# Attention stages and the overlapped output projection: later evacuation of the first head's output, earlier V scaling, a kept copy of one weight tile, and a new order of the tail products

A Trainium2 kernel in raw Bass, reviewed for correctness before it was run.

## The reference

~~~python
import math
import jax, jax.numpy as jnp
from jax import lax
import numpy as np
D_MODEL = 1024
BATCH = 1
SEQ = 512
DEPTH = 2
CONV_WIDTH = 3
A_WIDTH = D_MODEL // 2
A_HEADS = 8
B_WIDTH = D_MODEL // 2
POOL_WINDOWS = (2, 4, 8, 16)
N_POOL_GROUPS = len(POOL_WINDOWS)
POOL_GROUP = B_WIDTH // N_POOL_GROUPS
EVEN_IN = 3 * A_WIDTH + B_WIDTH
HEAD_DIM = 64
N_HEADS = D_MODEL // HEAD_DIM
DILATED_PAIRS = ((128, 1), (512, 4), (2048, 16))
N_REL_BUCKETS = 32
REL_MAX_DISTANCE = 2048
D_FF = 2816
EPS = 1e-6
MASK_VALUE = -1e30
N_EVEN = (DEPTH + 1) // 2
N_ODD = DEPTH // 2
kernel_name = "hybrid_conv_pool_dilated_attn_trunk"
def rmsnorm(x, g):
    x32 = x.astype(jnp.float32)
    y = x32 * lax.rsqrt(jnp.mean(x32 * x32, axis=-1, keepdims=True) + EPS)
    return (y * g.astype(jnp.float32)).astype(x.dtype)
def causal_dwconv3(x, w):
    S = x.shape[1]
    xp = jnp.pad(x, ((0, 0), (CONV_WIDTH - 1, 0), (0, 0)))
    y = xp[:, 0:S] * w[0]
    for i in range(1, CONV_WIDTH):
        y = y + xp[:, i:i + S] * w[i]
    return y
def causal_window_mean(p, k):
    S = p.shape[1]
    cs = jnp.cumsum(p, axis=1)
    cs_prev = jnp.pad(cs, ((0, 0), (k, 0), (0, 0)))[:, :S]
    cnt = jnp.minimum(jnp.arange(1, S + 1), k).astype(jnp.float32)[None, :, None]
    return (cs - cs_prev) / cnt
def t5_causal_bucket(dist):
    max_exact = N_REL_BUCKETS // 2
    d = jnp.maximum(dist, 1).astype(jnp.float32)
    large = max_exact + (jnp.log(d / max_exact) / math.log(REL_MAX_DISTANCE / max_exact)
                         * (N_REL_BUCKETS - max_exact)).astype(jnp.int32)
    large = jnp.minimum(large, N_REL_BUCKETS - 1)
    return jnp.where(dist < max_exact, dist, large)
def conv_pool_mixer(xn, w_in, conv_w, pool_w, pool_scale, w_out):
    B, S, _ = xn.shape
    proj = xn @ w_in
    h, gate_b, gate_c, pin = jnp.split(proj, [A_WIDTH, 2 * A_WIDTH, 3 * A_WIDTH], axis=-1)
    ya = gate_b * causal_dwconv3(gate_c * h, conv_w)
    p32 = pin.astype(jnp.float32).reshape(B, S, N_POOL_GROUPS, POOL_GROUP)
    pooled = jnp.stack([causal_window_mean(p32[:, :, g], k)
                        for g, k in enumerate(POOL_WINDOWS)], axis=2) - p32
    yb = jnp.einsum('bsgc,gcd->bsgd', pooled, pool_w.astype(jnp.float32))
    yb = (yb.reshape(B, S, B_WIDTH) * pool_scale.astype(jnp.float32)).astype(xn.dtype)
    return jnp.concatenate([ya, yb], axis=-1) @ w_out
def dilated_branch(q, k, v, rel_table, window, dil):
    B, S, H, E = q.shape
    n = window // dil
    QB = n
    L = S // dil
    nb = -(-L // QB)
    Lp = nb * QB
    def residues(t):
        return jnp.swapaxes(t.reshape(B, L, dil, H, E), 1, 2)
    qr = jnp.pad(residues(q), ((0, 0), (0, 0), (0, Lp - L), (0, 0), (0, 0)))
    kp = jnp.pad(residues(k), ((0, 0), (0, 0), (n, Lp - L), (0, 0), (0, 0)))
    vp = jnp.pad(residues(v), ((0, 0), (0, 0), (n, Lp - L), (0, 0), (0, 0)))
    def key_blocks(t):
        prev = t[:, :, :Lp].reshape(B, dil, nb, QB, H, E)
        cur = t[:, :, n:].reshape(B, dil, nb, QB, H, E)
        return jnp.concatenate([prev, cur], axis=3)
    qb = qr.reshape(B, dil, nb, QB, H, E)
    kb = key_blocks(kp)
    vb = key_blocks(vp)
    a = jnp.arange(QB)[:, None]
    c = jnp.arange(2 * QB)[None, :]
    rel = a + n - c
    key_pos = jnp.arange(nb)[:, None] * QB - n + jnp.arange(2 * QB)[None, :]
    valid = ((rel >= 0) & (rel <= n))[None] & (key_pos >= 0)[:, None, :]
    bias = rel_table.astype(jnp.float32)[t5_causal_bucket(jnp.clip(rel, 0, n) * dil)]
    bias = jnp.transpose(bias, (2, 0, 1))
    s = jnp.einsum('bdnqhe,bdnkhe->bdnhqk', qb, kb) * (HEAD_DIM ** -0.5) + bias
    s = jnp.where(valid[None, None, :, None], s, MASK_VALUE)
    m = jnp.max(s, axis=-1)
    p = jnp.exp(s - m[..., None])
    den = jnp.sum(p, axis=-1)
    m = jnp.swapaxes(m, 3, 4)
    den = jnp.swapaxes(den, 3, 4)
    o = jnp.einsum('bdnhqk,bdnkhe->bdnqhe', p, vb) / den[..., None]
    def from_blocks(t):
        rest = t.shape[5:]
        t = t.reshape((B, dil, Lp, H) + rest)[:, :, :L]
        return jnp.swapaxes(t, 1, 2).reshape((B, S, H) + rest)
    return from_blocks(o), from_blocks(m), from_blocks(den)
def dilated_attention(xn, w_qkv, g_q, g_k, w_o, rel_table):
    B, S, D = xn.shape
    qkv = (xn @ w_qkv).reshape(B, S, 3, N_HEADS, HEAD_DIM).astype(jnp.float32)
    q = rmsnorm(qkv[:, :, 0], g_q)
    k = rmsnorm(qkv[:, :, 1], g_k)
    v = qkv[:, :, 2]
    outs, maxes, dens = [], [], []
    for window, dil in DILATED_PAIRS:
        o, m, den = dilated_branch(q, k, v, rel_table, window, dil)
        outs.append(o)
        maxes.append(m)
        dens.append(den)
    outs = jnp.stack(outs)
    maxes = jnp.stack(maxes)
    dens = jnp.stack(dens)
    wts = dens * jnp.exp(maxes - jnp.max(maxes, axis=0, keepdims=True))
    o = jnp.sum(wts[..., None] * outs, axis=0) / jnp.sum(wts, axis=0)[..., None]
    return o.reshape(B, S, D).astype(xn.dtype) @ w_o
def conv_glu_ffn(xn, w_up, conv_w, conv_b, w_down):
    u = causal_dwconv3(xn @ w_up, conv_w) + conv_b
    gate, up = jnp.split(u, 2, axis=-1)
    return (jax.nn.silu(gate) * up) @ w_down
def setup_inputs(seed: int = 0) -> dict:
    key = jax.random.key(seed)
    ks = jax.random.split(key, 20)
    f32 = jnp.float32
    def nrm(k, shape, scale):
        return jax.random.normal(k, shape, f32) * scale
    return {
        "x": nrm(ks[0], (BATCH, SEQ, D_MODEL), 1.0),
        "rel_bias": nrm(ks[1], (N_REL_BUCKETS, N_HEADS), 0.5),
        "even_norm": 1.0 + nrm(ks[2], (N_EVEN, D_MODEL), 0.02),
        "even_w_in": nrm(ks[3], (N_EVEN, D_MODEL, EVEN_IN), D_MODEL ** -0.5),
        "even_conv_w": nrm(ks[4], (N_EVEN, CONV_WIDTH, A_WIDTH), CONV_WIDTH ** -0.5),
        "even_pool_w": nrm(ks[5], (N_EVEN, N_POOL_GROUPS, POOL_GROUP, POOL_GROUP), POOL_GROUP ** -0.5),
        "even_pool_scale": 1.0 + nrm(ks[6], (N_EVEN, B_WIDTH), 0.02),
        "even_w_out": nrm(ks[7], (N_EVEN, D_MODEL, D_MODEL), D_MODEL ** -0.5),
        "odd_norm": 1.0 + nrm(ks[8], (N_ODD, D_MODEL), 0.02),
        "odd_w_qkv": nrm(ks[9], (N_ODD, D_MODEL, 3 * D_MODEL), D_MODEL ** -0.5),
        "odd_q_norm": 1.0 + nrm(ks[10], (N_ODD, HEAD_DIM), 0.02),
        "odd_k_norm": 1.0 + nrm(ks[11], (N_ODD, HEAD_DIM), 0.02),
        "odd_w_o": nrm(ks[12], (N_ODD, D_MODEL, D_MODEL), D_MODEL ** -0.5),
        "ffn_norm": 1.0 + nrm(ks[13], (DEPTH, D_MODEL), 0.02),
        "ffn_w_up": nrm(ks[14], (DEPTH, D_MODEL, 2 * D_FF), D_MODEL ** -0.5),
        "ffn_conv_w": nrm(ks[15], (DEPTH, CONV_WIDTH, 2 * D_FF), CONV_WIDTH ** -0.5),
        "ffn_conv_b": nrm(ks[16], (DEPTH, 2 * D_FF), 0.02),
        "ffn_w_down": nrm(ks[17], (DEPTH, D_FF, D_MODEL), D_FF ** -0.5),
    }
def reference(x, rel_bias, even_norm, even_w_in, even_conv_w, even_pool_w, even_pool_scale,
              even_w_out, odd_norm, odd_w_qkv, odd_q_norm, odd_k_norm, odd_w_o,
              ffn_norm, ffn_w_up, ffn_conv_w, ffn_conv_b, ffn_w_down):
    for layer in range(DEPTH):
        i = layer // 2
        if layer % 2 == 0:
            x = x + conv_pool_mixer(rmsnorm(x, even_norm[i]), even_w_in[i], even_conv_w[i],
                                    even_pool_w[i], even_pool_scale[i], even_w_out[i])
        else:
            x = x + dilated_attention(rmsnorm(x, odd_norm[i]), odd_w_qkv[i], odd_q_norm[i],
                                      odd_k_norm[i], odd_w_o[i], rel_bias)
        x = x + conv_glu_ffn(rmsnorm(x, ffn_norm[layer]), ffn_w_up[layer], ffn_conv_w[layer],
                             ffn_conv_b[layer], ffn_w_down[layer])
    return x
_drawn_inputs = setup_inputs
def setup_inputs(seed=0):
    import zlib
    import numpy as np
    out = dict(_drawn_inputs(seed))
    spreads = {}
    factors = {'even_pool_scale': 5.192,
     'odd_norm': 8.0,
     'odd_q_norm': 8.0,
     'odd_k_norm': 8.0,
     'ffn_norm': 3.309,
     'ffn_conv_b': 3.44}
    for name, (base, spread) in spreads.items():
        noise = np.random.default_rng([zlib.crc32(name.encode()), seed]).standard_normal(out[name].shape)
        drawn = base * np.exp(spread * noise) if base else spread * noise
        out[name] = __import__('jax').numpy.asarray(drawn.astype(out[name].dtype))
    for name, factor in factors.items():
        out[name] = (out[name] * factor).astype(out[name].dtype)
    return out
~~~

## The kernel before

This version passed the check below.

Parts that the change does not touch are left out, as marked.

~~~python
from contextlib import ExitStack
import math
import numpy as np
import concourse.bass as bass
from concourse import mybir
F32 = mybir.dt.float32
F32R = mybir.dt.float32r
I32 = mybir.dt.int32
ALU = mybir.AluOpType
ACT = mybir.ActivationFunctionType
P = 128
SEQ = 512
D = 1024
KT = D // P
TB = SEQ // P
D_FF = 2816
FT = D_FF // P
A_WIDTH = D // 2
GROUPS = A_WIDTH // P
POOL_WINDOWS = (2, 4, 8, 16)
PAD = max(POOL_WINDOWS)
TAPS = 3
HEAD = 64
PAIRS = D // (2 * HEAD)
DILATED = ((128, 1), (512, 4), (2048, 16))
BUCKETS = 32
REL_MAX = 2048
EPS = 1e-6
MASKED = -1e30
NVEC = SEQ + 2 * P
RING = 4
SLOT = KT * P
DOWN_SPLIT = (6, 6, 5, 5)
assert sum(DOWN_SPLIT) == FT
U_IN = 0
U_OUT = U_IN + 4 * GROUPS
U_UP0 = U_OUT + KT
U_DOWN0 = U_UP0 + 2 * FT
U_QKV = U_DOWN0 + 4 * KT
U_WO = U_QKV + 4 * PAIRS
U_UP1 = U_WO + KT
U_DOWN1 = U_UP1 + 2 * FT
UNITS = U_DOWN1 + 4 * KT
assert all(u % RING == 0 for u in (U_OUT, U_UP0, U_DOWN0, U_QKV, U_WO, U_UP1, U_DOWN1, UNITS))
C_GAIN = 0
C_QK = C_GAIN + 4 * KT
C_CONVA = C_QK + 2
C_PSCALE = C_CONVA + TAPS * GROUPS
C_FFN = C_PSCALE + GROUPS
C_ONE = C_FFN + 2 * FT * 8
C_HEAD = C_ONE + 1
C_INV = C_HEAD + 2
C_IDENT = C_INV + GROUPS * PAD
NPAR = C_IDENT + P
MIX = 0
POOLED = 8
POOLW = 12
QT = 8
KTILE = 12
KREST = 8
VT = 10
PT = 16
VW = 4 * HEAD
SCORES = sum(P * (b + 1) for b in range(TB))
PACK = [(3, 0, 512), (2, 512, 384), (0, 896, 128), (1, 1024, 256)]
MAGIC = float(0x5F3759DF)
# ... lines 67 to 82 left out
class Steps:
    def __init__(self, eng, sem):
        self.eng, self.sem, self.base, self.n = eng, sem, 0, 0
    def link(self, instruction):
        self.n += 1
        instruction.then_inc(self.sem, 1)
        self.eng.wait_ge(self.sem, self.base + self.n)
    def loop(self, i, first, per):
        self.before = self.base + self.n
# ... lines 92 to 95 left out
def trunk(nc, xt, params, onehot, count, rel, poolw, w_in, w_out, w_up, w_down, w_qkv, w_o, out):
    bias_rows = nc.dram_tensor("bias_rows", [2 * PAIRS, NVEC], F32, kind="Internal").ap()
    with ExitStack() as ctx:
        def sb(name, shape, dt=F32):
            return ctx.enter_context(nc.sbuf_tensor(name, shape, dt))
        def sem(name):
            return ctx.enter_context(nc.semaphore(name))
        x = sb("x", [P, KT, SEQ])
        xh = sb("xh", [P, KT, SEQ], F32R)
        xl = sb("xl", [P, KT, SEQ], F32R)
        bh = sb("bh", [P, FT, SEQ], F32R)
        bl = sb("bl", [P, FT, SEQ], F32R)
        raw = [sb(f"raw{s}", [P, SLOT]) for s in range(RING)]
        wh = [sb(f"wh{s}", [P, SLOT], F32R) for s in range(RING)]
        wl = [sb(f"wl{s}", [P, SLOT], F32R) for s in range(RING)]
        par = sb("par", [P, NPAR])
        rstd = sb("rstd", [P, SEQ])
        acc = sb("acc", [P, SEQ])
        sq = sb("sq", [P, SEQ])
        small = sb("small", [P, 5, 16])
        guess = sb("guess", [P, 16], I32)
        epsv = sb("epsv", [P, TB])
        gqs = sb("gqs", [P, 1])
        work = sb("work", [P, 6200])
        def tiles(sizes):
            at, views = 0, []
            for n in sizes:
                views.append(work[:, at:at + n])
                at += n
            assert at <= 6200
            return views
        hs, zc, cv, ya, pin, pa, pb, pooled, cs, poolraw = tiles(
# ... lines 128 to 140 left out
        bank = [ctx.enter_context(nc.psum_tensor(f"bank{b}", [P, SEQ], F32)) for b in range(4)]
        spt = ctx.enter_context(nc.psum_tensor("spt", [P, 3 * SEQ], F32))
        obank = ctx.enter_context(nc.psum_tensor("obank", [P, SEQ], F32))
# ... lines 144 to 198 left out
        s_qn = sem("s_qn")
        s_qh = sem("s_qh")
        s_kh = sem("s_kh")
        s_ql = sem("s_ql")
        s_s = sem("s_s")
        s_neg = sem("s_neg")
        s_e = sem("s_e")
        s_p = sem("s_p")
        s_pt = sem("s_pt")
        s_pth = sem("s_pth")
        s_ptl = sem("s_ptl")
        s_pv = sem("s_pv")
        s_oh = sem("s_oh")
        s_of = sem("s_of")
        s_ol = sem("s_ol")
        s_store = sem("s_store")
        def col(c):
            return par[:, bass.ds(c, 1)] if not isinstance(c, int) else par[:, c:c + 1]
        def tile(buf, k):
            if isinstance(k, int):
                return buf[:, k, :]
            return buf[:, bass.ds(k, 1), :].rearrange("p a t -> p (a t)")
        def plain(ap):
            return ap.bitcast(F32)
        ident = par[:, C_IDENT:C_IDENT + P]
        def half(h):
            return slice(h * HEAD, (h + 1) * HEAD)
        def spread(view, dims):
            return bass.AP(tensor=view.tensor, offset=view.offset, ap=[view.ap[0]] + dims)
        bhf = bh[:, :, :].rearrange("p a t -> p (a t)")
        blf = bl[:, :, :].rearrange("p a t -> p (a t)")
        def v_tile(parity):
            at = VT * SEQ + parity * TB * VW
            return blf[:, at:at + TB * VW]
        def v_heads(parity, lo):
            start, step = (HEAD, HEAD) if lo else (0, 3 * HEAD)
            return spread(v_tile(parity)[:, start:start + 1], [[VW, TB], [step, 2], [1, HEAD]])
# ... lines 236 to 241 left out
        def _(sp):
            def load(u, s, dst, src, first=False):
                if not first:
                    sp.wait_ge(s_lo, u - RING + 1)
                sp.dma_start(dst, src).then_inc(s_raw[s], 16)
            def pick(w, i):
# ... lines 248 to 257 left out
            with sp.Fori(1, GROUPS) as i:
                for s in range(RING):
                    load(U_IN + i * 4 + s, s, raw[s][:], pick(w_in, i * 4 + s))
            def residual_loads(base, w):
                with sp.Fori(0, KT // RING) as i:
                    for s in range(RING):
# ... lines 264 to 287 left out
        def _(pool):
            def rest(u, s):
                pool.wait_ge(s_hi, u + 1)
                nc.gpsimd.tensor_tensor(wl[s][:], raw[s][:], plain(wh[s][:]), ALU.subtract).then_inc(s_lo, 1)
            pool.wait_ge(s_lo, 1)
            for s in range(1, RING):
                rest(s, s)
# ... lines 295 to 298 left out
        def _(act):
            def round_unit(q, s, first=False):
                act.wait_ge(s_raw[s], (q + 1) * 16)
                if not first:
                    act.wait_ge(s_unit, q * RING + (s - RING + 1))
                nc.scalar.activation(wh[s][:], raw[s][:], ACT.Copy).then_inc(s_hi, 1)
            def ahead(base, i, j, per=RING):
                round_unit(base // RING + i * (per // RING) + (j + 3) // RING, (j + 3) % RING)
            def prep_first(k):
                act.wait_ge(s_xin[k // 2], 16)
                nc.scalar.activation(xh[:, k, :], x[:, k, :], ACT.Copy, scale=col(C_GAIN + k)).then_inc(s_xh, 1)
                if k >= len(sq_first):
                    act.wait_ge(s_acc, k - len(sq_first) + 2)
# ... lines 312 to 318 left out
            def keep_rstd(norm):
                act.wait_ge(s_bc, norm + 1)
                nc.scalar.activation(rstd[:], nbank, ACT.Copy).then_inc(s_rstd, 1)
            act.wait_ge(s_par, 16)
            for n in range(3):
# ... lines 324 to 328 left out
            act.wait_ge(s_pool, 16)
            nc.scalar.activation(bh[:, POOLW, :], poolraw, ACT.Copy).then_inc(s_pwh, 1)
            for g in range(GROUPS):
                if g == 0:
# ... lines 333 to 341 left out
                act.wait_ge(s_ya, g + 1)
                nc.scalar.activation(bh[:, MIX + g, :], ya, ACT.Copy).then_inc(s_yah, 1)
                ahead(U_IN, g, 3)
                act.wait_ge(s_pd, g + 1)
                nc.scalar.activation(bh[:, POOLED + g, :], pooled, ACT.Copy).then_inc(s_pdh, 1)
                if g == 0:
                    act.wait_ge(s_bv, 1)
                    act.dma_start(bias_rows, bv_sb[0:2 * PAIRS, :]).then_inc(s_rows, 16)
            for g in range(GROUPS):
                act.wait_ge(s_yb, g + 1)
                nc.scalar.activation(bh[:, MIX + GROUPS + g, :], bank[g][:], ACT.Copy,
                                     scale=col(C_PSCALE + g)).then_inc(s_ybh, 1)
            def residual(norm, base):
                for n in range(KT):
                    if n or norm == 1:
# ... lines 357 to 360 left out
            def ffn(layer, up, down):
                keep = 2 * layer + 1
                def hidden(i, j, first=False):
                    f = i * 2 + (layer * FT + j)
                    c = C_FFN + layer * FT * 8 + j * 8
# ... lines 366 to 377 left out
                    if not first:
                        act.wait_ge(s_h, f)
                        nc.scalar.activation(tile(bh, i * 2 + (j - 1)), hf, ACT.Copy).then_inc(s_hh, 1)
                    act.wait_ge(s_t0, f * 2 + 1)
                    nc.scalar.activation(sg, ug, ACT.Silu).then_inc(s_silu, 1)
# ... lines 383 to 388 left out
                act.wait_ge(s_h, (layer + 1) * FT)
                nc.scalar.activation(bh[:, FT - 1, :], hf, ACT.Copy).then_inc(s_hh, 1)
                for s in range(1, RING):
                    ahead(down, 0, s)
                with act.Fori(1, KT if layer == 0 else KT - 1) as n:
                    ahead(down, n, 0)
                    if layer == 0:
                        prep(2, n - 1)
                    for s in range(1, RING):
                        ahead(down, n, s)
                if layer == 0:
                    prep(2, KT - 1)
                else:
                    ahead(down, KT - 1, 0)
            residual(1, U_OUT)
            ffn(0, U_UP0, U_DOWN0)
            def stage(p, parity, qkv=True, a=True, b=True):
                if b:
                    round_pt((p - 2) * 2 + 1)
                if a:
                    ahead(U_QKV, p - 1, 3)
                if isinstance(p, int) and p == PAIRS:
                    ahead(U_WO, 0, 0)
                if qkv:
                    if isinstance(p, int) and p == 0:
                        round_unit(U_QKV // RING, 3)
                        keep_rstd(2)
                    else:
                        ahead(U_QKV, p, 0)
                    squares(p, 0, parity)
                if b:
                    round_output(p - 2, 1)
                if a:
                    exponentials((p - 1) * 2, 0, p - 1)
                    act.wait_ge(s_vt, p)
                    nc.scalar.activation(v_heads(1 - parity, lo=False),
                                         mbank[:].rearrange("q (b h c) -> q b h c", b=TB, h=2),
                                         ACT.Copy).then_inc(s_vh, 1)
                if qkv:
                    ahead(U_QKV, p, 1)
                if qkv:
                    squares(p, 1, parity)
                if a:
                    round_pt((p - 1) * 2)
                if qkv:
                    ahead(U_QKV, p, 2)
                    act.wait_ge(s_qn, p * 2 + 1)
                    for h in range(2):
                        rows = half(h)
                        nc.scalar.activation(bh[rows, QT + 2 * parity + h, :], qg[rows, :],
                                             ACT.Copy).then_inc(s_qh, 1)
                if a:
                    exponentials((p - 1) * 2 + 1, 1, p - 1)
                    round_output(p - 1, 0)
                if qkv:
                    act.wait_ge(s_qn, p * 2 + 2)
                    for h in range(2):
                        for copy in (h, 1 - h):
                            nc.scalar.activation(bh[half(copy), KTILE + 2 * parity + h, :],
                                                 kg[half(h), :], ACT.Copy).then_inc(s_kh, 1)
            def round_output(pair, h):
                rows = half(h)
                act.wait_ge(s_pv, pair * 2 + (h + 1))
                nc.scalar.activation(tile(bh, pair + MIX)[rows, :], obank[rows, :],
                                     ACT.Copy).then_inc(s_oh, 1)
            def squares(p, which, parity):
                act.wait_ge(s_unit, p * 4 + (U_QKV + which + 1))
                if not (isinstance(p, int) and p == 0):
                    act.wait_ge(s_st, p)
                nc.scalar.activation((sqq, sqk)[which], bank[which][:], ACT.Square).then_inc(s_qs, 1)
                if not (isinstance(p, int) and p == 0):
                    act.wait_ge(s_ql, p * 4 + (2 * which - 2))
                gain = gqs[:] if which == 0 else col(C_QK + 1)
                nc.scalar.activation((qg, kg)[which], bank[which][:], ACT.Copy,
                                     scale=gain).then_inc(s_qs, 1)
            def exponentials(head, h, pair):
# ... lines 465 to 476 left out
            def round_pt(head):
                act.wait_ge(s_pt, head + 1)
                for at, end in ((0, SEQ), (SEQ, SCORES)):
                    nc.scalar.activation(pth[:, at:end], spt[:, at:end], ACT.Copy).then_inc(s_pth, 1)
            act.wait_ge(s_rows, 16)
            for h in range(2):
# ... lines 483 to 493 left out
        def _(dve):
# ... lines 495 to 512 left out
            def prep(norm, k, squares=sq[:]):
                dve.wait_ge(s_xh, k + (norm * KT + 1))
                nc.vector.scalar_tensor_tensor(tile(xl, k), tile(x, k), col(k + (C_GAIN + norm * KT)),
                                               plain(tile(xh, k)), ALU.mult, ALU.subtract).then_inc(s_xl, 1)
                dve.wait_ge(s_sq, k + (norm * KT + 1))
                dve.wait_ge(s_acc, k + (norm * (KT + 1) + 1))
                nc.vector.tensor_tensor(acc[:], acc[:], squares, ALU.add).then_inc(s_acc, 1)
            def norm_rsqrt(norm):
# ... lines 521 to 524 left out
                rsqrt(TB, lambda t, y: nc.vector.scalar_tensor_tensor(
                    small[:, 3, 0:TB], t, 1.5, y, ALU.add, ALU.mult).then_inc(s_rn, 1))
            dve.wait_ge(s_par, 16)
            link(nc.vector.tensor_scalar(gqs[:], col(C_QK), HEAD ** -0.5, None, ALU.mult))
            clear_acc()
            for k in range(KT):
                prep(0, k, sq_first[k % len(sq_first)])
                if k == 1:
                    dve.wait_ge(s_hi, 1)
                    nc.vector.tensor_tensor(wl[0][:], raw[0][:], plain(wh[0][:]),
                                            ALU.subtract).then_inc(s_lo, 1)
            norm_rsqrt(0)
            dve.wait_ge(s_setup, 48)
# ... lines 538 to 550 left out
            for g in range(GROUPS):
                def scaled(dst, j):
                    dve.wait_ge(s_unit, U_IN + 4 * g + j + 1)
                    return nc.vector.tensor_tensor(dst, bank[j][:], rstd[:], ALU.mult)
                scaled(hs, 0).then_inc(s_inev, 1)
                scaled(cs, 1).then_inc(s_inev, 1)
                dve.wait_ge(s_inev, 4 * g + 2)
                nc.vector.tensor_tensor(zc[:, 2:], hs, cs, ALU.mult).then_inc(s_zc, 1)
                dve.wait_ge(s_cv, g + 1)
                for tap in (1, 0):
# ... lines 561 to 563 left out
                dve.wait_ge(s_inev, 4 * g + 3)
                nc.vector.tensor_tensor(ya, cs, cv, ALU.mult).then_inc(s_ya, 1)
                dve.wait_ge(s_yah, g + 1)
                nc.vector.tensor_tensor(bl[:, MIX + g, :], ya, plain(bh[:, MIX + g, :]),
# ... lines 568 to 575 left out
                assert n == POOL_WINDOWS[g]
                link(nc.vector.scalar_tensor_tensor(pooled, src[:, PAD:], 1.0 / n, pin[:, PAD:],
                                                    ALU.mult, ALU.subtract))
                inv = par[:, C_INV + g * PAD:C_INV + (g + 1) * PAD]
                link(nc.vector.tensor_tensor(small[:, 0, :], src[:, PAD:2 * PAD], inv, ALU.mult))
                nc.vector.tensor_tensor(pooled[:, 0:PAD], small[:, 0, :], pin[:, PAD:2 * PAD],
                                        ALU.subtract).then_inc(s_pd, 1)
                dve.wait_ge(s_pdh, g + 1)
                nc.vector.tensor_tensor(bl[:, POOLED + g, :], pooled, plain(bh[:, POOLED + g, :]),
                                        ALU.subtract).then_inc(s_pdl, 1)
            for g in range(GROUPS):
                dve.wait_ge(s_ybh, g + 1)
                nc.vector.scalar_tensor_tensor(bl[:, MIX + GROUPS + g, :], bank[g][:], col(C_PSCALE + g),
                                               plain(bh[:, MIX + GROUPS + g, :]),
                                               ALU.mult, ALU.subtract).then_inc(s_ybl, 1)
            def add_residual(n, used, block_bank):
                dve.wait_ge(s_unit, used)
                nc.vector.tensor_tensor(tile(x, n), block_bank, tile(x, n), ALU.add).then_inc(s_x, 1)
            def start_norm(norm):
                dve.wait_ge(s_ms, norm)
                clear_acc()
            def residual(phase, base):
                start_norm(phase + 1)
                for n in range(KT):
                    early = phase == 2 and n < RING
                    add_residual(n, base + n + 1, bank[n][:] if early else rbank[n % 2])
                    if n:
                        prep(phase + 1, n - 1)
                prep(phase + 1, KT - 1)
                norm_rsqrt(phase + 1)
            def ffn(layer, up, down):
                for buf in zg + zu:
                    link(nc.vector.memset(buf[:, 0:2], 0.0))
                dve.wait_ge(s_rstd, 2 * layer + 2)
                def hidden(i, j, first=False):
                    f = i * 2 + (layer * FT + j)
                    c = C_FFN + layer * FT * 8 + j * 8
                    for n, buf in enumerate((zg[j], zu[j])):
                        dve.wait_ge(s_unit, i * 4 + (up + 2 * j + n + 1))
                        nc.vector.tensor_tensor(buf[:, 2:], bank[2 * j + n][:], rstd[:],
                                                ALU.mult).then_inc(s_z, 1)
                    if not first:
                        finish(f, 1 - j)
                    for tap, done, before in ((1, s_t1, s_id), (0, s_t0, s_t1)):
                        for n, (z, u) in enumerate(((zg[j], ug), (zu[j], uu[j]))):
                            dve.wait_ge(before, f * 2 + (n + 1))
                            nc.vector.scalar_tensor_tensor(
                                u, z[:, tap:tap + SEQ], col(i * 16 + (c + 4 * n + tap)), u,
                                ALU.mult, ALU.add).then_inc(done, 1)
                    if not first:
                        rest(f, i * 2 + (j - 1))
                def finish(f, j):
                    dve.wait_ge(s_silu, f)
                    dve.wait_ge(s_t0, f * 2)
                    if not isinstance(f, int) or f > 1:
                        dve.wait_ge(s_hl, f - 1)
                    nc.vector.tensor_tensor(hf, sg, uu[j], ALU.mult).then_inc(s_h, 1)
                def rest(f, k):
                    dve.wait_ge(s_hh, f)
                    nc.vector.tensor_tensor(tile(bl, k), hf, plain(tile(bh, k)), ALU.subtract).then_inc(s_hl, 1)
                hidden(0, 0, True)
                hidden(0, 1)
# ... lines 638 to 668 left out
            def probabilities(head):
                dve.wait_ge(s_e, head * 4 + 4)
                link(nc.vector.reciprocal(rden[:], den[:]))
                for b, at, w in PACK:
                    last = nc.vector.tensor_scalar(sc[:, at:at + w], sc[:, at:at + w], rden[:, b:b + 1],
                                                   None, ALU.mult)
                last.then_inc(s_p, 1)
            def rest_pt(head):
                for n, (at, end) in enumerate(((0, SEQ), (SEQ, SCORES))):
                    dve.wait_ge(s_pth, head * 2 + (n + 1))
                    nc.vector.tensor_tensor(ptl[:, at:end], spt[:, at:end], plain(pth[:, at:end]),
                                            ALU.subtract).then_inc(s_ptl, 1)
            def stage(p, parity, qkv=True, a=True, b=True):
                if b:
                    rest_pt((p - 2) * 2 + 1)
                if a:
                    dve.wait_ge(s_unit, p * 4 + U_QKV)
                    if not b:
                        assert p == 1
                    else:
                        dve.wait_ge(s_vt, p - 1)
                    nc.vector.tensor_tensor(vf, bank[2][:], rstd[:], ALU.mult).then_inc(s_vf, 1)
                    scores((p - 1) * 2, 0, p)
                if b:
                    rest_output(p - 2, 1)
                if a:
                    probabilities((p - 1) * 2)
                    dve.wait_ge(s_vh, p)
                    nc.vector.tensor_tensor(v_heads(1 - parity, lo=True),
                                            mbank[:].rearrange("q (b h c) -> q b h c", b=TB, h=2),
                                            plain(v_heads(1 - parity, lo=False)), ALU.subtract).then_inc(s_vl, 1)
                    rest_pt((p - 1) * 2)
                if qkv:
                    dve.wait_ge(s_st, p + 1)
                    ms = small[:, 0, :].rearrange("q (w b h) -> q w b h", w=2, b=TB)
                    link(nc.vector.tensor_tensor(
                        ms, mbank[:, 0:16].rearrange("q (w b h) -> q w b h", w=2, b=TB),
                        spread(epsv[:], [[0, 2], [1, TB], [0, 2]]), ALU.add))
                    rsqrt(16, lambda t, y: widen(0))
                    widen(1)
                    normalise(p, 0, parity)
                if a:
                    scores((p - 1) * 2 + 1, 1, p)
                if qkv:
                    normalise(p, 1, parity)
                    for h in range(2):
                        dve.wait_ge(s_qh, p * 2 + (h + 1))
                        at = QT + 2 * parity + h
                        nc.vector.tensor_tensor(bh[half(1 - h), at, :], qg[half(h), :],
                                                plain(bh[half(h), at, :]), ALU.subtract).then_inc(s_ql, 1)
                if a:
                    probabilities((p - 1) * 2 + 1)
                if a:
                    rest_output(p - 1, 0)
                if qkv:
                    for h in range(2):
                        dve.wait_ge(s_kh, p * 4 + (2 * h + 1))
                        nc.vector.tensor_tensor(bl[half(h), KREST + parity, :], kg[half(h), :],
                                                plain(bh[half(h), KTILE + 2 * parity + h, :]),
                                                ALU.subtract).then_inc(s_ql, 1)
            def rest_output(pair, h):
                rows = half(h)
                dve.wait_ge(s_oh, pair * 2 + (h + 1))
                if h or not isinstance(pair, int) or pair:
                    dve.wait_ge(s_ol, pair * 2 + h)
                nc.vector.tensor_tensor(left_over[rows, :], obank[rows, :],
                                        plain(tile(bh, pair + MIX)[rows, :]), ALU.subtract).then_inc(s_of, 1)
                dve.wait_ge(s_of, pair * 2 + (h + 1))
                nc.vector.tensor_tensor(tile(bl, pair + MIX)[rows, :], obank[half(1 - h), :],
                                        left_over[rows, :], ALU.add).then_inc(s_ol, 1)
            def widen(which):
                c = which * 2 * TB
                t, y = (spread(small[:, n, c:c + 1], [[1, 2 * TB], [0, HEAD]]) for n in (2, 4))
                wide = (rq, rk)[which].rearrange("q (c e) -> q c e", e=HEAD)
                nc.vector.scalar_tensor_tensor(wide, t, 1.5, y, ALU.add, ALU.mult).then_inc(s_r, 1)
            def normalise(p, which, parity):
                dve.wait_ge(s_rb, p * 2 + (which + 1))
                dve.wait_ge(s_qs, p * 4 + (2 * which + 2))
                buf = (qg, kg)[which]
                nc.vector.tensor_tensor(buf, mbank[:], buf, ALU.mult).then_inc(s_qn, 1)
            dve.wait_ge(s_rstd, 3)
            stage(0, 0, a=False, b=False)
# ... lines 751 to 761 left out
        def _(pe):
            mm = nc.tensor.matmul
            def product(dst, s, at, hi, lo, first, last):
                w = slice(at * P, (at + 1) * P)
                mm(dst, wh[s][:, w], hi, start=first, stop=False)
                mm(dst, wh[s][:, w], lo, start=False, stop=False)
                return mm(dst, wl[s][:, w], hi, start=False, stop=last)
            def unit_ready(u):
                pe.wait_ge(s_lo, u + 1)
            def project(dst, u, s, buf_h=xh, buf_l=xl, at=0):
                unit_ready(u)
                for k in range(KT):
                    last = product(dst, s, k, buf_h[:, at + k, :], buf_l[:, at + k, :], k == 0, k == KT - 1)
                last.then_inc(s_unit, 1)
            def norm_stats(norm):
                pe.wait_ge(s_acc, (norm + 1) * (KT + 1))
# ... lines 778 to 786 left out
            def first_two(norm, u):
                for k in range(KT):
# ... lines 789 to 793 left out
                    for n in range(2):
# ... lines 795 to 797 left out
                        if k == KT - 1:
                            last.then_inc(s_unit, 1)
            pe.wait_ge(s_par, 16)
            for k0 in (0, KT // 2):
                for n in range(2):
# ... lines 803 to 808 left out
                    if k0:
                        last.then_inc(s_unit, 1)
            norm_stats(0)
            pe.wait_ge(s_setup, 48)
            heads = 2 * PAIRS
            mm(obank[0:heads, :], rel_sb[0:BUCKETS, :], oh_sb[0:BUCKETS, 0:SEQ], start=True, stop=True).then_inc(s_bvmm, 1)
            mm(bank[3][0:heads, 0:NVEC - SEQ], rel_sb[0:BUCKETS, :], oh_sb[0:BUCKETS, SEQ:NVEC],
               start=True, stop=True).then_inc(s_bvmm, 1)
            project(bank[2][:], U_IN + 2, 2)
            norm_spread(0)
# ... lines 819 to 826 left out
            def out_tile(k):
                for n in range(2):
                    last = product(rbank[n], n, k, bh[:, MIX + k, :], bl[:, MIX + k, :], k == 0, k == KT - 1)
                    if k == KT - 1:
                        last.then_inc(s_unit, 1)
            for g in range(GROUPS):
                pe.wait_ge(s_yal, g + 1)
                out_tile(g)
            pe.wait_ge(s_pwl, 1)
            for g in range(GROUPS):
# ... lines 837 to 841 left out
                mm(bank[g][:], bh[:, POOLW, w], moving[1], start=False, stop=False)
                mm(bank[g][:], bl[:, POOLW, w], moving[0], start=False, stop=True).then_inc(s_yb, 1)
            for g in range(GROUPS):
                pe.wait_ge(s_ybl, g + 1)
                out_tile(GROUPS + g)
            def residual(phase, base, first=0):
                for n in range(first, KT):
                    if n >= first + 2 or first == 2:
# ... lines 850 to 852 left out
            def ffn(layer, up, down):
# ... lines 854 to 857 left out
                with pe.Fori(1, FT // 2) as i:
                    for j in range(4):
                        pe.wait_ge(s_z, i * 4 + (layer * 2 * FT + j - 3))
                        project(bank[j][:], i * 4 + (up + j), j)
                def down_block(i, j, first=False):
                    k = 0
                    for s, count_ in enumerate(DOWN_SPLIT):
# ... lines 865 to 867 left out
                        for at in range(count_):
                            last = product(rbank[j], s, at, bh[:, k, :], bl[:, k, :], k == 0, k == FT - 1)
                            k += 1
                        last.then_inc(s_unit, 1)
                down_block(0, 0, True)
                down_block(0, 1)
# ... lines 874 to 877 left out
            ffn(0, U_UP0, U_DOWN0)
            def qkv_part(p, which, s, k0, k1, at=0):
                for k in range(k0, k1):
                    last = product(bank[which][:], s, k - at, xh[:, k, :], xl[:, k, :], k == 0, k == KT - 1)
                return last
            def free_bank(p, which):
                if not (isinstance(p, int) and p == 0):
                    if which == 2:
                        pe.wait_ge(s_vf, p)
                    else:
                        pe.wait_ge(s_qs, p * 4 + (2 * which - 2))
            def score_blocks(head, h, parity, first=False):
                pe.wait_ge(s_ql, (head - h) * 2 + 4)
                pe.wait_ge(s_kh, (head - h) * 2 + 4)
# ... lines 892 to 909 left out
            def outputs(pair, h, parity):
# ... lines 911 to 913 left out
                if h or not isinstance(pair, int) or pair:
                    pe.wait_ge(s_ol, pair * 2 + h)
                where = {b: (at, w) for b, at, w in PACK}
                for j in range(TB):
# ... lines 918 to 922 left out
                last.then_inc(s_pv, 1)
            def stage(p, parity, qkv=True, a=True, b=True):
                begin = isinstance(p, int) and p == 0
                if begin:
# ... lines 927 to 939 left out
                if qkv and not begin:
                    qkv_part(p, 0, 0, 6, KT).then_inc(s_unit, 1)
                    free_bank(p, 1)
                    unit_ready(p * 4 + (U_QKV + 1))
# ... lines 944 to 950 left out
                if qkv and not begin:
                    qkv_part(p, 1, 1, 3, KT).then_inc(s_unit, 1)
                if qkv:
                    free_bank(p, 2)
# ... lines 955 to 958 left out
                if qkv:
                    qkv_part(p, 2, 2, 2, KT // 2).then_inc(s_unit, 1)
                    pe.wait_ge(s_qs, p * 4 + 3)
                    if a:
# ... lines 963 to 972 left out
                if qkv:
# ... lines 974 to 978 left out
                    if not begin:
                        spread_norm(p, 1)
                    qkv_part(p, 2, 3, 7, KT, at=KT // 2).then_inc(s_unit, 1)
            def turn_v(pair):
                pe.wait_ge(s_vf, pair + 1)
                pe.wait_ge(s_qn, pair * 2 + 2)
                for n in range(TB):
                    last = nc.tensor.transpose(mbank[:, n * P:(n + 1) * P], vf[:, n * P:(n + 1) * P], ident)
                last.then_inc(s_vt, 1)
            def spread_norm(p, which):
                pe.wait_ge(s_r, p * 2 + (which + 1))
                if which:
                    pe.wait_ge(s_qn, p * 2 + 1)
                for n in range(TB):
                    last = nc.tensor.transpose(mbank[:, n * P:(n + 1) * P],
                                               (rq, rk)[which][:, n * P:(n + 1) * P], ident)
                last.then_inc(s_rb, 1)
            stage(0, 0, a=False, b=False)
            stage(1, 1, b=False)
            with pe.Fori(1, PAIRS // 2) as i:
                stage(i * 2, 0)
                stage(i * 2 + 1, 1)
            def wo_part(n, k0, k1):
                if k0 == 0:
                    unit_ready(U_WO + n)
                for k in range(k0, k1):
                    pe.wait_ge(s_ol, 2 * k + 2)
                    last = product(bank[n][:], n, k, bh[:, MIX + k, :], bl[:, MIX + k, :], k == 0, k == KT - 1)
                if k1 == KT:
                    last.then_inc(s_unit, 1)
            end = PAIRS - 1
            pe.wait_ge(s_qs, 4 * PAIRS)
            wo_part(0, 0, 3)
            transposes(2 * end - 1)
            wo_part(0, 3, 6)
            wo_part(1, 0, 1)
            score_blocks(2 * end, 0, 1)
            outputs(end - 1, 1, 0)
            turn_v(end)
            wo_part(1, 1, 6)
            transposes(2 * end)
            wo_part(2, 0, 4)
            score_blocks(2 * end + 1, 1, 1)
            outputs(end, 0, 1)
            wo_part(2, 4, 6)
            for n in range(3):
                wo_part(n, 6, 7)
            wo_part(3, 0, 1)
            transposes(2 * end + 1)
            wo_part(3, 1, 5)
            outputs(end, 1, 1)
            wo_part(3, 5, 7)
            for n in range(3):
                wo_part(n, 7, 8)
            wo_part(3, 7, 8)
            residual(2, U_WO, first=4)
            ffn(1, U_UP1, U_DOWN1)
def column_tiles(w):
    k, n = w.shape
    return w.reshape(k // P, P, n // P, P).transpose(2, 1, 0, 3).reshape(n // P, P, k)
def pack_params(even_norm, odd_norm, ffn_norm, q_norm, k_norm, conv_a, pool_scale, ffn_w, ffn_b):
    out = np.zeros((P, NPAR), np.float32)
    for n, g in enumerate((even_norm[0], ffn_norm[0], odd_norm[0], ffn_norm[1])):
        out[:, C_GAIN + n * KT:C_GAIN + (n + 1) * KT] = g.reshape(KT, P).T
    out[:, C_QK] = np.concatenate([q_norm[0]] * 2)
    out[:, C_QK + 1] = np.concatenate([k_norm[0]] * 2)
    out[:, C_CONVA:C_PSCALE] = conv_a[0].reshape(TAPS, GROUPS, P).transpose(2, 1, 0).reshape(P, -1)
    out[:, C_PSCALE:C_FFN] = pool_scale[0].reshape(GROUPS, P).T
    taps = np.concatenate([ffn_w, ffn_b[:, None]], axis=1)
    taps = taps.reshape(2, TAPS + 1, 2, FT, P).transpose(4, 0, 3, 2, 1)
# ... lines 1049 to 1056 left out
def build(nc, shapes):
    ins = [nc.dram_tensor(name, shape, F32, kind="ExternalInput").ap() for name, shape in shapes.items()]
    out = nc.dram_tensor("out_t", [KT, P, SEQ], F32, kind="ExternalOutput").ap()
# ... lines 1060 to 1092 left out
~~~

## The change

The change moves work off the critical path between the attention pairs. V is scaled into `vf` as soon as its projection ends, and the first head's output is rounded and split at the start of the next stage. In the tail, more of the output projection is placed between the attention steps. The last 128-column tile of the first `w_o` unit is copied to `kept_h` and `kept_l`, so ring slot 0 is released one product early and the next unit can be rounded sooner.

~~~diff
--- before.py
+++ after.py
@@ -107,8 +107,10 @@
         bl = sb("bl", [P, FT, SEQ], F32R)
         raw = [sb(f"raw{s}", [P, SLOT]) for s in range(RING)]
         wh = [sb(f"wh{s}", [P, SLOT], F32R) for s in range(RING)]
         wl = [sb(f"wl{s}", [P, SLOT], F32R) for s in range(RING)]
+        kept_h = sb("kept_h", [P, P], F32R)
+        kept_l = sb("kept_l", [P, P], F32R)
         par = sb("par", [P, NPAR])
         rstd = sb("rstd", [P, SEQ])
         acc = sb("acc", [P, SEQ])
         sq = sb("sq", [P, SEQ])
@@ -210,8 +212,10 @@
         s_pv = sem("s_pv")
         s_oh = sem("s_oh")
         s_of = sem("s_of")
         s_ol = sem("s_ol")
+        s_kept = sem("s_kept")
+        s_wo0 = sem("s_wo0")
         s_store = sem("s_store")
         def col(c):
             return par[:, bass.ds(c, 1)] if not isinstance(c, int) else par[:, c:c + 1]
         def tile(buf, k):
@@ -404,8 +408,10 @@
             ffn(0, U_UP0, U_DOWN0)
             def stage(p, parity, qkv=True, a=True, b=True):
                 if b:
                     round_pt((p - 2) * 2 + 1)
+                    if not isinstance(p, int) or p <= PAIRS:
+                        round_output(p - 2, 0)
                 if a:
                     ahead(U_QKV, p - 1, 3)
                 if isinstance(p, int) and p == PAIRS:
                     ahead(U_WO, 0, 0)
@@ -438,15 +444,22 @@
                         nc.scalar.activation(bh[rows, QT + 2 * parity + h, :], qg[rows, :],
                                              ACT.Copy).then_inc(s_qh, 1)
                 if a:
                     exponentials((p - 1) * 2 + 1, 1, p - 1)
+                if isinstance(p, int) and p == PAIRS:
                     round_output(p - 1, 0)
+                    keep_w_o()
                 if qkv:
                     act.wait_ge(s_qn, p * 2 + 2)
                     for h in range(2):
                         for copy in (h, 1 - h):
                             nc.scalar.activation(bh[half(copy), KTILE + 2 * parity + h, :],
                                                  kg[half(h), :], ACT.Copy).then_inc(s_kh, 1)
+            def keep_w_o():
+                act.wait_ge(s_lo, U_WO + 1)
+                at = slice((KT - 1) * P, KT * P)
+                nc.scalar.activation(kept_h[:], plain(wh[0][:, at]), ACT.Copy).then_inc(s_kept, 1)
+                nc.scalar.activation(kept_l[:], plain(wl[0][:, at]), ACT.Copy).then_inc(s_kept, 1)
             def round_output(pair, h):
                 rows = half(h)
                 act.wait_ge(s_pv, pair * 2 + (h + 1))
                 nc.scalar.activation(tile(bh, pair + MIX)[rows, :], obank[rows, :],
@@ -587,19 +600,22 @@
                 dve.wait_ge(s_ybh, g + 1)
                 nc.vector.scalar_tensor_tensor(bl[:, MIX + GROUPS + g, :], bank[g][:], col(C_PSCALE + g),
                                                plain(bh[:, MIX + GROUPS + g, :]),
                                                ALU.mult, ALU.subtract).then_inc(s_ybl, 1)
-            def add_residual(n, used, block_bank):
-                dve.wait_ge(s_unit, used)
+            def add_residual(n, used, block_bank, done=s_unit):
+                dve.wait_ge(done, used)
                 nc.vector.tensor_tensor(tile(x, n), block_bank, tile(x, n), ALU.add).then_inc(s_x, 1)
             def start_norm(norm):
                 dve.wait_ge(s_ms, norm)
                 clear_acc()
             def residual(phase, base):
                 start_norm(phase + 1)
                 for n in range(KT):
                     early = phase == 2 and n < RING
-                    add_residual(n, base + n + 1, bank[n][:] if early else rbank[n % 2])
+                    if early and n == 0:
+                        add_residual(n, 1, bank[n][:], s_wo0)
+                    else:
+                        add_residual(n, base + n + 1, bank[n][:] if early else rbank[n % 2])
                     if n:
                         prep(phase + 1, n - 1)
                 prep(phase + 1, KT - 1)
                 norm_rsqrt(phase + 1)
@@ -680,15 +696,11 @@
                                             ALU.subtract).then_inc(s_ptl, 1)
             def stage(p, parity, qkv=True, a=True, b=True):
                 if b:
                     rest_pt((p - 2) * 2 + 1)
+                    if not isinstance(p, int) or p <= PAIRS:
+                        rest_output(p - 2, 0)
                 if a:
-                    dve.wait_ge(s_unit, p * 4 + U_QKV)
-                    if not b:
-                        assert p == 1
-                    else:
-                        dve.wait_ge(s_vt, p - 1)
-                    nc.vector.tensor_tensor(vf, bank[2][:], rstd[:], ALU.mult).then_inc(s_vf, 1)
                     scores((p - 1) * 2, 0, p)
                 if b:
                     rest_output(p - 2, 1)
                 if a:
@@ -717,11 +729,15 @@
                         nc.vector.tensor_tensor(bh[half(1 - h), at, :], qg[half(h), :],
                                                 plain(bh[half(h), at, :]), ALU.subtract).then_inc(s_ql, 1)
                 if a:
                     probabilities((p - 1) * 2 + 1)
-                if a:
+                if isinstance(p, int) and p == PAIRS:
                     rest_output(p - 1, 0)
                 if qkv:
+                    dve.wait_ge(s_unit, p * 4 + (U_QKV + 4))
+                    if a:
+                        dve.wait_ge(s_vt, p)
+                    nc.vector.tensor_tensor(vf, bank[2][:], rstd[:], ALU.mult).then_inc(s_vf, 1)
                     for h in range(2):
                         dve.wait_ge(s_kh, p * 4 + (2 * h + 1))
                         nc.vector.tensor_tensor(bl[half(h), KREST + parity, :], kg[half(h), :],
                                                 plain(bh[half(h), KTILE + 2 * parity + h, :]),
@@ -1003,35 +1019,40 @@
                     unit_ready(U_WO + n)
                 for k in range(k0, k1):
                     pe.wait_ge(s_ol, 2 * k + 2)
                     last = product(bank[n][:], n, k, bh[:, MIX + k, :], bl[:, MIX + k, :], k == 0, k == KT - 1)
-                if k1 == KT:
+                if k1 == (KT if n else KT - 1):
                     last.then_inc(s_unit, 1)
             end = PAIRS - 1
             pe.wait_ge(s_qs, 4 * PAIRS)
-            wo_part(0, 0, 3)
+            wo_part(0, 0, 5)
             transposes(2 * end - 1)
-            wo_part(0, 3, 6)
-            wo_part(1, 0, 1)
+            wo_part(0, 5, 6)
+            wo_part(1, 0, 3)
             score_blocks(2 * end, 0, 1)
             outputs(end - 1, 1, 0)
             turn_v(end)
-            wo_part(1, 1, 6)
+            wo_part(1, 3, 6)
+            wo_part(2, 0, 3)
             transposes(2 * end)
-            wo_part(2, 0, 4)
+            wo_part(2, 3, 6)
+            pe.wait_ge(s_kept, 2)
+            wo_part(0, 6, 7)
             score_blocks(2 * end + 1, 1, 1)
             outputs(end, 0, 1)
-            wo_part(2, 4, 6)
-            for n in range(3):
+            for n in (1, 2):
                 wo_part(n, 6, 7)
-            wo_part(3, 0, 1)
+            wo_part(3, 0, 5)
             transposes(2 * end + 1)
-            wo_part(3, 1, 5)
+            wo_part(3, 5, 7)
             outputs(end, 1, 1)
-            wo_part(3, 5, 7)
-            for n in range(3):
-                wo_part(n, 7, 8)
-            wo_part(3, 7, 8)
+            pe.wait_ge(s_ol, 2 * KT)
+            hi, lo = bh[:, MIX + KT - 1, :], bl[:, MIX + KT - 1, :]
+            mm(bank[0][:], kept_h[:], hi, start=False, stop=False)
+            mm(bank[0][:], kept_h[:], lo, start=False, stop=False)
+            mm(bank[0][:], kept_l[:], hi, start=False, stop=True).then_inc(s_wo0, 1)
+            for n in range(1, RING):
+                wo_part(n, KT - 1, KT)
             residual(2, U_WO, first=4)
             ffn(1, U_UP1, U_DOWN1)
 def column_tiles(w):
     k, n = w.shape
~~~

## The check

The check is the build for the chip, then a run in the instruction-level simulator with its race detector on. The run must end, and the outputs must be finite and agree with the reference within bounds. The ways it can end:

A. it passes
B. a data race: two accesses to the same memory (SBUF, PSUM or DRAM) that nothing orders, a PSUM bank conflict among them
C. a semaphore race: a wait that different increments can meet, or an increment or clear that is not ordered with a wait and can change what the wait sees
D. deadlock or hang: instructions wait on each other for ever, whether the build finds the cycle, the simulator stops, or the run times out
E. NaN or inf turns up in an output or on the way
F. wrong values: finite, but they differ from the reference by more than the check allows
G. a read of memory that was never written or still holds another tile's data, or an access out of bounds
H. the build refuses the kernel: no space, an operand or instruction that the hardware rules do not allow, or a check of the builder such as low-precision accumulation
I. the chip stops the program with an error

## The review, before the run

**PE tail against ACT stage `PAIRS` (least trusted).** PE now runs, with `end = 7`: `transposes(14)`, `wo_part(2, 3, 6)`, `pe.wait_ge(s_kept, 2)`, `wo_part(0, 6, 7)`, `score_blocks(15, 1, 1)`, `outputs(7, 0, 1)`.

`s_kept` is incremented only by the two activations in `keep_w_o()`. The only call to that function is in ACT's `stage` at `p == PAIRS`, after `exponentials(15, 1, 7)` and `round_output(7, 0)`.

`round_output(7, 0)` begins with `act.wait_ge(s_pv, pair * 2 + (h + 1))`, which is 15. Each `outputs` call adds one to `s_pv`. When PE reaches the `s_kept` wait it has issued (0,0) through (6,1), so `s_pv` is 14. The fifteenth increment is `outputs(end, 0, 1)`, three lines below PE's wait.

ACT in fact stops sooner. `exponentials(15)` needs the DVE's scores of head 15, and those need `score_blocks(15)`, which is also below the wait. ACT runs in program order, so it cannot reach `keep_w_o` first.

The cycle is: PE waits for ACT's copy; ACT waits for head 15's scores and output; PE issues those only after its wait. No other increment breaks it. The copy itself needs only `s_lo >= U_WO + 1`, so a call before `exponentials(15)` would have been satisfiable.

**Other counts and orders**
- `s_oh` and `s_ol`: the order stays (0,0), (0,1), (1,0) and so on. Stage 8 does (6,0), (6,1), (7,0); stage 9 skips the early call because 9 > `PAIRS` and does (7,1). The total is 16.
- `outputs(p-2, 1)` waits for `s_ol >= 2(p-2)+1`. The new early `rest_output(p-2, 0)` provides it and needs only `outputs(p-2, 0)` from the previous stage and this stage's transposes. This is safe. In the first loop trip the `s_ol` wait is for 0, which is harmless.
- `pth` and `ptl`: they are now rewritten before ACT has waited on the preceding `s_pv`. `s_pt` comes from PE transposes issued after those `outputs`, and matmuls complete in program order, so the overwrite is ordered.
- `vf`: the new wait `p * 4 + (U_QKV + 4)` is the end of V for pair p. For p >= 1 PE gets there right after `spread_norm(p, 1)`, which `normalise(p, 1)` already awaits; for pair 0 it gets there before `spread_norm(0, 1)`. `s_vt >= p` protects the previous contents. `s_vf` still totals 8.
- `bank[2]`: `wo_part(2, 0, 3)` follows `turn_v(end)`, which waits for `s_vf >= 8`. `bank[3]` is first written by the projection after `outputs(end, 0, 1)`, as before.
- `wo_part(0, 0, 5)` needs `s_ol >= 10` and `wo_part(0, 5, 6)` needs 12. Stage 7 leaves 12. `wo_part(0, 6, 7)` needs 14, from `rest_output(6, 1)`.
- Weights: units `U_WO` and `U_WO+1` are rounded in ACT stage 7, and `U_WO+2` and `U_WO+3` early in stage 8. All are ready without the copy.
- `s_unit`: `k1 == (KT if n else KT - 1)` gives exactly one increment per unit, in order. `add_residual(0)` correctly moves to `s_wo0`, since bank 0 is incomplete at the early release.
- Slot 0: ACT's next rounding of `wh[0]` waits for `s_unit >= U_WO + 1`, which `wo_part(0, 6, 7)` gives only after PE's wait for the copy's `s_kept`, and POOL rewrites `wl[0]` only after that rounding's `s_hi`. This is safe if it is reached.
- k coverage: n = 0 covers 0–6 plus the kept tile 7; n = 1, 2, 3 cover 0–7 once each. Start and stop flags agree.
- Space: two more [128, 128] fp32r tiles cost 1 KiB per partition. The visible tiles sum to about 218 KiB of the 224 KiB, so this should fit, though some allocations are out of sight.
- DVE `link` counts per trip do not change.

The Trainium skill's "Debugging Trainium Hangs" lists an unsatisfiable set of semaphore waits as a first cause of a hang, and this tail contains one.

Chances: A 2%, B 1%, C 1%, D 94%, E 0%, F 1%, G 0%, H 1%, I 0%.

Forecast: D.

## The result

The version deadlocked.

~~~text
DeadlockException: Deadlock detected!
simulate(): machine quiescent with 30 timeline(s) still parked — deadlock:
  core 0 I-1294: parked on DeviceAcquire { device: Engine { engine: Activation, component: WAIT_STAGE }, role: OTHER, parts: DeviceParts { mask: 65535, mode: 0 } }
  core 0 I-1294: parked on SemWait { wait: SyncWait { sync_type: semaphore, id: 164, ant_name: Some("s_neg"), wait_mode: sem_ge_imm, wait_value: Some(61), wait_reg: None }, receive_overhead_ns: 8 }
  core 0 I-1296: parked on DeviceAcquire { device: Engine { engine: Activation, component: WAIT_STAGE }, role: OTHER, parts: DeviceParts { mask: 65535, mode: 0 } }
  core 0 I-1298: parked on DeviceAcquire { device: Engine { engine: Activation, component: WAIT_STAGE }, role: OTHER, parts: DeviceParts { mask: 65535, mode: 0 } }
  core 0 I-1300: parked on DeviceAcquire { device: Engine { engine: Activation, component: WAIT_STAGE }, role: OTHER, parts: DeviceParts { mask: 65535, mode: 0 } }
  core 0 I-1302: parked on DeviceAcquire { device: Engine { engine: Activation, component: WAIT_STAGE }, role: OTHER, parts: DeviceParts { mask: 65535, mode: 0 } }
  core 0 I-1304: parked on DeviceAcquire { device: Engine { engine: Activation, component: WAIT_STAGE }, role: OTHER, parts: DeviceParts { mask: 65535, mode: 0 } }
  core 0 I-1305: parked on DeviceAcquire { device: Engine { engine: Activation, component: WAIT_STAGE }, role: OTHER, parts: DeviceParts { mask: 65535, mode: 0 } }
  core 0 I-1307: parked on DeviceAcquire { device: Engine { engine: Activation, component: WAIT_STAGE }, role: OTHER, parts: DeviceParts { mask: 65535, mode: 0 } }
  core 0 I-1308: parked on DeviceAcquire { device: Engine { engine: Activation, component: ISSUE_QUEUE }, role: OTHER, parts: DeviceParts { mask: 65535, mode: 0 } }
  core 0 I-2725: parked on SemWait { wait: SyncWait { sync_type: semaphore, id: 163, ant_name: Some("s_s"), wait_mode: sem_ge_imm, wait_value: Some(16), wait_reg: None }, receive_overhead_ns: 7 }
  core 0 I-2726: parked on DeviceAcquire { device: Engine { engine: DVE, component: WAIT_STAGE }, role: OTHER, parts: DeviceParts { mask: 65535, mode: 0 } }
  core 0 I-2727: parked on DeviceAcquire { device: Engine { engine: DVE, component: WAIT_STAGE }, role: OTHER, parts: DeviceParts { mask: 65535, mode: 0 } }
  core 0 I-2728: parked on DeviceAcquire { device: Engine { engine: DVE, component: WAIT_STAGE }, role: OTHER, parts: DeviceParts { mask: 65535, mode: 0 } }
  core 0 I-2729: parked on DeviceAcquire { device: Engine { engine: DVE, component: WAIT_STAGE }, role: OTHER, parts: DeviceParts { mask: 65535, mode: 0 } }
[cut]
~~~

## The repair

A later version passed the same check. Against the failing version:

~~~diff
--- before.py
+++ after.py
@@ -430,30 +430,31 @@
                     nc.scalar.activation(v_heads(1 - parity, lo=False),
                                          mbank[:].rearrange("q (b h c) -> q b h c", b=TB, h=2),
                                          ACT.Copy).then_inc(s_vh, 1)
                 if qkv:
                     ahead(U_QKV, p, 1)
                 if qkv:
                     squares(p, 1, parity)
                 if a:
                     round_pt((p - 1) * 2)
+                if isinstance(p, int) and p == PAIRS:
+                    keep_w_o()
                 if qkv:
                     ahead(U_QKV, p, 2)
                     act.wait_ge(s_qn, p * 2 + 1)
                     for h in range(2):
                         rows = half(h)
                         nc.scalar.activation(bh[rows, QT + 2 * parity + h, :], qg[rows, :],
                                              ACT.Copy).then_inc(s_qh, 1)
                 if a:
                     exponentials((p - 1) * 2 + 1, 1, p - 1)
                 if isinstance(p, int) and p == PAIRS:
                     round_output(p - 1, 0)
-                    keep_w_o()
                 if qkv:
                     act.wait_ge(s_qn, p * 2 + 2)
                     for h in range(2):
                         for copy in (h, 1 - h):
                             nc.scalar.activation(bh[half(copy), KTILE + 2 * parity + h, :],
                                                  kg[half(h), :], ACT.Copy).then_inc(s_kh, 1)
             def keep_w_o():
                 act.wait_ge(s_lo, U_WO + 1)
                 at = slice((KT - 1) * P, KT * P)
~~~

## Which parts matter

Each of these was run through the same check:

- only the part of the repair at lines 439 to 439 (from `if qkv:`) of the failing version: passed the check
- only the part of the repair at lines 450 to 450 (from `keep_w_o()`) of the failing version: deadlocked, as before

## Why

**The fault.** PE waits for a copy that ACT makes only after work that PE issues later. PE's tail reads, in this order:

- `transposes(2 * end)`
- `wo_part(2, 3, 6)`
- `pe.wait_ge(s_kept, 2)`
- `wo_part(0, 6, 7)`
- `score_blocks(2 * end + 1, 1, 1)`
- `outputs(end, 0, 1)`

With `end = 7`, the scores of head 15 and the output of pair 7, head 0 both stand below the wait.

ACT's stage at `p == PAIRS` reads, in this order:

- `round_pt((p - 1) * 2)`
- `exponentials((p - 1) * 2 + 1, 1, p - 1)`, which is head 15
- `round_output(p - 1, 0)`
- `keep_w_o()`

The two activations in `keep_w_o()` are the only increments of `s_kept`.

**The cycle.** The wait for `s_kept` holds PE above `score_blocks(15)`. The DVE's `scores(15)` therefore gets no scores. ACT's `exponentials(15)` gets nothing from the DVE, and ACT does not reach `keep_w_o()`, which lies below it.

**The message.** ACT's first parked wait is on `s_neg` with value 61, which is 15 * 4 + 1, the first of four blocks of head 15. The DVE's first parked wait is on `s_s` with value 16, which is 15 + 1. The bodies of `scores` and `exponentials` are left out, and that of `score_blocks` is partly left out. The two values are read as counts per head, which agrees with `dve.wait_ge(s_e, head * 4 + 4)`. PE's own entry is not among the printed lines of the report.

There is a second barrier behind the first. `round_output(7, 0)` needs `s_pv >= 15`, and PE has issued only 14 calls of `outputs` before its wait. A copy placed between `exponentials(15)` and `round_output(7, 0)` would still hang at the first barrier.

**The repair.** It calls `keep_w_o()` right after `round_pt(14)`. What ACT needs from PE in stage 8 up to that point comes from PE lines above the wait, either in PE's stages up to 7 or from these lines of the tail:

- `transposes(13)` and `transposes(14)`
- `score_blocks(14)`
- `outputs(6, 1)`
- `turn_v(7)`

The copy's own condition is `s_lo >= U_WO + 1`. It concerns a unit that ACT rounds in stage 7 and POOL then finishes.

**What the parts show.** The added early call alone passed the check. In that run the late call also remains, so the tile is copied twice and `s_kept` reaches 4. ACT still makes the second copy in stage 8. PE reads `kept_h` only after `outputs(end, 1, 1)`, which depends on ACT's `round_pt(15)` in stage 9.

Removing the late call alone deadlocked, as it must, because nothing then increments `s_kept`. The removal is therefore only tidying, and the early call is the cure. It removes the cycle itself and does not hide it from the checker: PE's wait, its position and its value are unchanged.

The rest of the change needed no repair. The earlier V scaling, the later `round_output` and `rest_output`, `s_wo0` and the new order of the products all stay in the version that passed. Moving PE's wait below `outputs(end, 0, 1)` might also break the cycle (not run).

## On a chip

It should hang on a chip as well, since the cycle lies in the program order of three engines and in the semaphore waits of the code, and no timing breaks it. The Trainium skill's "Debugging Trainium Hangs" names an unsatisfiable set of semaphore waits as a cause of hangs at the kernel level. No run on a chip is shown.

## The review in hindsight

The review was right, and one step decided it. It asked who increments `s_kept`, found a single call in ACT's stage `PAIRS`, and compared what stands above that call with what stands below `pe.wait_ge(s_kept, 2)`. Counting `s_pv` to 14 against the required 15 proved one cycle. The remark that ACT "in fact stops sooner" at `exponentials(15)` matches the `s_neg` wait of 61 in the report. The review also proposed a call before `exponentials(15)`, which is where the repair puts it.

One side remark was weaker than it looked. The space line set about 218 KiB against 224 KiB and did not mention the descriptor scratch. The Trainium skill's "SBUF — State Buffer" leaves about 208 KiB after that scratch, so the argument did not close the question. The build accepted the allocation, and the forecast did not depend on it.

## What to carry to other kernels

When a change adds a semaphore between two in-order engines, list what the producer must pass before its increment and what the consumer issues only after its wait. If anything appears in both lists, directly or through a third engine, and nothing else supplies it, the program hangs. When work is reordered in a hand-scheduled tail, place a helper call by where its own inputs are ready and its destination is free, and not beside the code it resembles, and check the waits at the new place in the same way. Count the semaphore at the wait with real numbers: 14 increments against a wait for 15 settles the matter before any run.
